# A change to a kernel

A Trainium2 kernel in Tile for eight cores. Each change is traced through the code before it is run; then its result is given, and at the end why.

## The inputs

From the reference program:

~~~python
D_MODEL = 1024
BATCH = 1
SEQ = 2048
DEPTH = 1
POOL_WIDTH = 256
POOL_GROUPS = 4
POOL_WINDOWS = (2, 4, 8, 16)
POOL_GROUP_DIM = POOL_WIDTH // POOL_GROUPS
HGRN_HEADS = 4
HGRN_DK = 64
HGRN_DV = 64
HGRN_WIDTH = HGRN_HEADS * HGRN_DV
HGRN_CHUNK = 64
MIN_F = 1e-20
CONV_WIDTH = 256
CONV_K = 3
DIFF_HEADS = 4
DIFF_DH = 64
DIFF_WIDTH = DIFF_HEADS * 2 * DIFF_DH
Q_BLOCK = 128
N_BRANCH = 4
EPS = 1e-6
NEG = -1e30
IN_SPLITS = (
    POOL_WIDTH, POOL_WIDTH,
    HGRN_HEADS * HGRN_DK, HGRN_HEADS * HGRN_DK, HGRN_WIDTH, HGRN_WIDTH,
    CONV_WIDTH, CONV_WIDTH, CONV_WIDTH, CONV_WIDTH,
    DIFF_WIDTH, DIFF_WIDTH, DIFF_WIDTH, DIFF_WIDTH,
    N_BRANCH * D_MODEL,
)
D_IN = sum(IN_SPLITS)
IN_OFFSETS = tuple(int(v) for v in np.cumsum(IN_SPLITS)[:-1])
kernel_name = "hybrid_pool_hgrn2_conv_diffattn_block"
_drawn_inputs = setup_float32
def setup_float32(seed: int = 0) -> dict:
    key = jax.random.key(0)
    ks = jax.random.split(key, 20)
    def nrm(k, shape, s):
        return jax.random.normal(k, shape, jnp.float32) * s
    D = D_MODEL
    return {
        "x": nrm(ks[0], (BATCH, SEQ, D), 1.0),
        "c": nrm(ks[1], (BATCH, D), 1.0),
        "w_ada": nrm(ks[2], (DEPTH, D, 3 * D), 0.5 * D ** -0.5),
        "b_ada": nrm(ks[3], (DEPTH, 3 * D), 0.02),
        "g_pre": 1.0 + nrm(ks[4], (DEPTH, D), 0.1),
        "g_post": 1.0 + nrm(ks[5], (DEPTH, D), 0.1),
        "w_in": nrm(ks[6], (DEPTH, D, D_IN), D ** -0.5),
        "pool_w": nrm(ks[7], (DEPTH, POOL_GROUPS, POOL_GROUP_DIM, POOL_GROUP_DIM), POOL_GROUP_DIM ** -0.5),
        "pool_scale": 1.0 + nrm(ks[8], (DEPTH, POOL_WIDTH), 0.1),
        "hgrn_lb": nrm(ks[9], (DEPTH, HGRN_HEADS * HGRN_DK), 1.0),
        "hgrn_norm": 1.0 + nrm(ks[10], (DEPTH, HGRN_DV), 0.1),
        "conv_w": nrm(ks[11], (DEPTH, CONV_K, CONV_WIDTH), CONV_K ** -0.5),
        "diff_lam": nrm(ks[12], (DEPTH, 4, DIFF_DH), 0.1),
        "diff_norm": 1.0 + nrm(ks[13], (DEPTH, 2 * DIFF_DH), 0.1),
        "w_merge_pool": nrm(ks[14], (DEPTH, POOL_WIDTH, D), POOL_WIDTH ** -0.5),
        "w_merge_hgrn": nrm(ks[15], (DEPTH, HGRN_WIDTH, D), HGRN_WIDTH ** -0.5),
        "w_merge_conv": nrm(ks[16], (DEPTH, CONV_WIDTH, D), CONV_WIDTH ** -0.5),
        "w_merge_diff": nrm(ks[17], (DEPTH, DIFF_WIDTH, D), DIFF_WIDTH ** -0.5),
        "w_out": nrm(ks[18], (DEPTH, D, D), D ** -0.5),
    }
def setup_float32(seed=0):
    import zlib
    import numpy as np
    out = dict(_drawn_inputs(seed))
    spreads = {}
    factors = {'pool_scale': 4.326, 'hgrn_norm': 3.684, 'diff_lam': 8.0, 'diff_norm': 4.211}
    for name, (base, spread) in spreads.items():
        noise = np.random.default_rng([zlib.crc32(name.encode()), seed]).standard_normal(out[name].shape)
        drawn = base * np.exp(spread * noise) if base else spread * noise
        out[name] = __import__('jax').numpy.asarray(drawn.astype(out[name].dtype))
    for name, factor in factors.items():
        out[name] = (out[name] * factor).astype(out[name].dtype)
    return out
def setup_inputs():
    return {k: jnp.asarray(v).astype(jnp.bfloat16) for k, v in setup_float32(0).items()}
~~~

## The kernel

This version passes the check below. Parts that the changes do not touch are left out, as marked.

~~~python
import contextlib
import numpy as np
import ml_dtypes
import concourse.bass as bass
from concourse import mybir
from concourse.kernels.custom_comms.mesh import (
    tile_mesh_allgather_device,
    tile_mesh_alltoall_device,
)
BF = mybir.dt.bfloat16
F32 = mybir.dt.float32
U8 = mybir.dt.uint8
AF = mybir.ActivationFunctionType
OP = mybir.AluOpType
# ... lines 15 to 18 left out
O_DQ, O_DK, O_DV, O_DG, O_MG = 2560, 3072, 3584, 4096, 4608
def input_shard_spec():
    eight = ("core_a", "core_b", "hbm")
    return {"w_ada": (None, None, eight), "b_ada": (None, eight)}
def _tables():
    s = np.arange(128)[:, None]
    t = np.arange(128)[None, :]
# ... lines 26 to 39 stand in the diff
        rows = slice(64 * (g % 2), 64 * (g % 2) + 64)
# ... lines 41 to 47 stand in the diff
    nc = tc.nc
    V, S, G, T, DMA = nc.vector, nc.scalar, nc.gpsimd, nc.tensor, nc.sync
    ET = mybir.EngineType
    out = outs[0]
    x = ins["x"][0]
    w_in = ins["w_in"][0]
# ... lines 54 to 57 left out
    pid = DMA.partition_id()
    pid_v = V.partition_id()
    def cols(lo, width):
        return w_in[:, lo : lo + width].rearrange("(k p) c -> p k c", p=128)
    def dcols(base, step, width):
        return w_in[:, bass.ds(step + base, width)].rearrange("(k p) c -> p k c", p=128)
    with contextlib.ExitStack() as stack:
        cst = stack.enter_context(tc.sbuf_pool(name="cst", bufs=1))
        big = stack.enter_context(tc.sbuf_pool(name="big", bufs=1))
        wrow = stack.enter_context(tc.sbuf_pool(name="wrow", bufs=3))
        tmp = stack.enter_context(tc.sbuf_pool(name="tmp", bufs=2))
        tm1 = stack.enter_context(tc.sbuf_pool(name="tm1", bufs=1))
        ptp = stack.enter_context(tc.sbuf_pool(name="ptp", bufs=3))
        p_g = stack.enter_context(tc.psum_pool(name="p_g", bufs=2))
        p_mm = stack.enter_context(tc.psum_pool(name="p_mm", bufs=1))
        p_s = stack.enter_context(tc.psum_pool(name="p_s", bufs=2))
        p_pv = stack.enter_context(tc.psum_pool(name="p_pv", bufs=1))
        p_ms = stack.enter_context(tc.psum_pool(name="p_ms", bufs=1))
        stack.enter_context(
            tc.manual_schedule(engines={ET.PE, ET.Activation, ET.DVE, ET.SP, ET.Pool})
        )
        def sync_dep(later, earlier):
            tc.add_manual_dep(
                later.ins, earlier.ins.name,
                mybir.DependencyInfo(mybir.DependencyClass.Sync, mybir.DependencyReason.DATA),
                reason="keep the exchange ahead on the queues",
            )
        def mm_tile(shape=(128, 512), dt=F32):
            return p_mm.tile(list(shape), dt, name="mm", tag="mm")
        def g_tile(shape=(128, 512), dt=F32):
            return p_g.tile(list(shape), dt, name="gt", tag="gt")
        def s_tile(shape=(128, 512), dt=F32):
            return p_s.tile(list(shape), dt, name="sp", tag="sp")
        def ms_tile(shape=(128, 512), dt=F32):
            return p_ms.tile(list(shape), dt, name="ms", tag="ms")
        early = tc.sbuf_pool(name="early", bufs=1)
        ear = early.__enter__()
        def wchunk(lo, n=512):
            t = wrow.tile([128, 8, 512], BF, name="wr", tag="wr")
            i = DMA.dma_start(out=t[:, :, 0:n], in_=cols(lo, n))
            return t, i
        NR = 28
        crow = ear.tile([16, 128], BF, name="crow")
# ... lines 101 to 112 stand in the diff
        xo = cst.tile([128, 2, 1024], BF, name="xo")
        DMA.dma_start(out=xo[:, 0], in_=x[bass.ds(pid * 128, 128), :])
        wd, _ = wchunk(O_DG)
        DMA.dma_start(out=xo[:, 1], in_=x[bass.ds(pid * 128 + 1024, 128), :])
        smr = ear.tile([16, 128], BF, name="smr")
# ... lines 118 to 120 left out
        DMA.dma_start(out=smr[0:2], in_=ins["pool_scale"][0].rearrange("(k p) -> k p", p=128))
        DMA.dma_start(out=smr[2:8], in_=ins["conv_w"][0].rearrange("t (k p) -> (t k) p", p=128))
        DMA.dma_start(out=smr[8:9], in_=ins["diff_norm"][0].unsqueeze(0))
        DMA.dma_start(
            out=smr[9:10].rearrange("a (k p) -> a k p", k=2),
            in_=ins["hgrn_norm"][0].unsqueeze(0).unsqueeze(0).to_broadcast([1, 2, 64]),
        )
        lam_in = cst.tile([128, 4, 64], BF, name="lam_in")
        DMA.dma_start(out=lam_in[:], in_=ins["diff_lam"][0].partition_broadcast(128))
        gpost = ear.tile([1, 1024], BF, name="gpost")
        DMA.dma_start(out=gpost[:], in_=ins["g_post"][0].unsqueeze(0))
        for q in range(2):
            r = slice(64 * q, 64 * q + 64)
            DMA.dma_start(out=pw[r, :, r], in_=ins["pool_w"][0, q::2].rearrange("j c d -> c j d"))
        mhalf = cst.tile([128, 8], F32, name="mhalf")
        G.memset(mhalf[:], -0.5)
        warm = cst.tile([128, 1], F32, name="warm")
        G.memset(warm[:], 1.0)
        G.tensor_tensor(warm[:], warm[:], mhalf[:, 0:1], OP.pow)
        def rpow(o, i):
            G.tensor_tensor(o, i, mhalf[:, 0 : o.shape[1]], OP.pow)
        ones_b = cst.tile([1, 128], BF, name="ones_b")
        V.memset(ones_b[:], 1.0)
        half_sel = cst.tile([128, 2], BF, name="half_sel")
# ... lines 145 to 151 stand in the diff
        cv = cst.tile([128, NR], F32, name="cv")
        V.tensor_copy(cv[:, 0:16], psv[:])
        cth = cst.tile([128, 8], F32, name="cth")
        S.activation(cth[:], cv[:, 0:8], AF.Tanh, scale=0.5)
        c2 = cst.tile([128, 8], BF, name="c2")
        V.scalar_tensor_tensor(c2[:], cth[:], 1.0, cv[:, 0:8], OP.add, OP.mult)
        psm = ms_tile((1, 384))
        for k in range(8):
            T.matmul(psm[:], c2[:, k : k + 1], wada[:, k, 0:384], start=(k == 0), stop=(k == 7))
# ... lines 161 to 166 left out
        HX = big.tile([128, 17, 8, 128], BF, name="HX", tag="hx")
        def row_scale(h):
            junk = ear.tile([128, 1024], BF, name="junk", tag="junk")
            S.activation(junk[:], xo[:, h], AF.Square, accum_out=ssx[:, h : h + 1])
            V.tensor_scalar(rsx[:, h : h + 1], ssx[:, h : h + 1], 1.0 / 1024, EPS, OP.mult, OP.add)
            rpow(rsx[:, h : h + 1], rsx[:, h : h + 1])
            V.tensor_scalar(xn[h][:], xo[:, h], rsx[:, h : h + 1], None, OP.mult)
        def row_send(h):
            ps = s_tile((128, 8, 128), BF)
            for k in range(8):
                T.transpose(ps[:, k], xn[h][:, 128 * k : 128 * k + 128], ident)
            i = V.tensor_copy(xs[h][:], ps[:])
            tile_mesh_allgather_device(
                tc, HX[:, 1 + 8 * h : 9 + 8 * h], xs[h][:], "R p k f -> S p R k f", replica_groups=GROUPS, stream=f"x{h}"
# ... lines 181 to 183 left out
        modi = V.scalar_tensor_tensor(modr[:], psm[:], 0.5, bada[:], OP.mult, OP.add)
        tile_mesh_allgather_device(
            tc, modg[:], modr[:], "R p f -> S p R f", replica_groups=GROUPS, stream="mod"
        )
        wg0, i = wchunk(O_MG)
# ... lines 189 to 197 stand in the diff
            (whg[:, :, 0:64], dcols(O_BQ, pair * 64, 64)),
            (whg[:, :, 64:128], dcols(O_BF, pair * 64, 64)),
            (wvi[:, :, 0:128], dcols(O_DV, pair * 128, 128)),
            (wvi[:, :, 128:160], dcols(O_BI, pid * 32, 32)),
        ):
            sync_dep(DMA.dma_start(out=dst, in_=src), x0)
        row_scale(1)
        mflat = modg[:].rearrange("p r f -> p (r f)")
        psd = ms_tile((128, 16))
        for k in range(16):
            T.matmul(psd[:, k : k + 1], mflat[:, 128 * k : 128 * k + 128], ones_b[:, 0:1], start=True, stop=True)
        shf = cst.tile([128, 8], F32, name="shf")
        V.tensor_copy(shf[:], psd[:, 0:8])
# ... lines 211 to 217 stand in the diff
            out=ramps[:], in_=t_ramps[bass.ds((pid + 7) // 8, 1), :, :].rearrange("a p k -> (a p) k")
# ... lines 219 to 225 stand in the diff
                    hr[:, k, h, 16:144], xs[h][:, k], sc1[:, k : k + 1], shf[:, k : k + 1], OP.mult, OP.add
                )
        V.memset(HX[:, 0, :, 112:128], 0.0)
        def modulate(h):
            for k in range(8):
                blkv = HX[:, 1 + 8 * h : 9 + 8 * h, k, :]
                if k in (2, 5):
                    S.activation(blkv, blkv, AF.Identity, scale=sc1[:, k : k + 1], bias=shf[:, k : k + 1])
                else:
                    V.tensor_scalar(blkv, blkv, sc1[:, k : k + 1], shf[:, k : k + 1], OP.mult, OP.add)
# ... lines 236 to 243 left out
        def channel_constants():
            psv2 = ms_tile((128, 16), BF)
            T.transpose(psv2[:], smr[:], ident[0:16, 0:16])
# ... lines 247 to 251 left out
            V.tensor_reduce(ls[:], lp[:], AX.X, OP.add)
            S.activation(ls[:], ls[:], AF.Exp)
            V.scalar_tensor_tensor(nlam[:], ls[:, 1:2], -0.2, ls[:, 0:1], OP.add, OP.subtract)
            V.tensor_tensor(gpr[:], mflat[:, 2048:3072], gpost[:], OP.mult)
            for c in range(2):
                pg = ms_tile()
                T.matmul(pg[:], ones_b[:], gpr[:, 512 * c : 512 * c + 512], start=True, stop=True)
                S.copy(gp[:, 512 * c : 512 * c + 512], pg[:])
        sg = {n: cst.tile([128, 4 if n == "d" else 2, 2, 128], BF, name=f"sg_{n}") for n in "abcd"}
        tht = [cst.tile([128, 2, 8, 128], BF, name=f"tht{b}") for b in range(4)]
        yp = cst.tile([128, 2, 2, 128], BF, name="yp")
        yc = cst.tile([128, 2, 2, 128], BF, name="yc")
        pooled = cst.tile([128, 2, 2, 128], BF, name="pooled")
        def row_mm(ps, w, m, halo):
            for k in range(8):
                T.matmul(
                    ps, w[:, k, 128 * m : 128 * m + 128],
                    hr[:, k, :, (0 if halo else 16) : 144],
# ... lines 270 to 274 left out
        def silu_gate(w, m, name, j):
            ps = g_tile((128, 2, 2, 128))
            for q in range(2):
                yield from row_mm(ps[:, q], w, m + q, False)
            th = tmp.tile([128, 2, 2, 128], BF, name="thg", tag="thg")
            S.activation(th[:], ps[:], AF.Tanh, scale=0.5)
            V.scalar_tensor_tensor(sg[name][:, j : j + 2], th[:], 1.0, ps[:], OP.add, OP.mult)
            charge(0.6)
        def mgate(w, b, m0):
            for q in range(2):
                ps = g_tile((128, 2, 2, 128))
                for j in range(2):
                    yield from row_mm(ps[:, j], w, 2 * q + j, False)
# ... lines 288 to 291 left out
        def pool_branch(w):
            for j in range(2):
# ... lines 294 to 299 left out
                for lev in range(4 if j else 2):
                    d = 1 << lev
                    nxt = tm1.tile([128, 2, 144], F32, name=f"pl{lev}", tag=f"pl{lev}")
                    lo = 2 * d - 1
# ... lines 304 to 306 left out
                for q in range(2):
                    rows = slice(64 * q, 64 * q + 64)
# ... lines 309 to 313 left out
                    rt = tmp.tile([128, 16], F32, name="rt", tag="rt")
# ... lines 315 to 322 left out
        def conv_branch(w1, w2):
            for j in range(2):
# ... lines 325 to 327 left out
                S.copy(cx[:], px[:])
                pc = g_tile((128, 2, 144))
                yield from row_mm(pc[:], w2, 2 + j, True)
# ... lines 331 to 334 left out
                V.scalar_tensor_tensor(y[:], z[:, :, 15:143], cv[:, 20 + j : 21 + j], y[:], OP.mult, OP.add)
                V.scalar_tensor_tensor(y[:], z[:, :, 16:144], cv[:, 22 + j : 23 + j], y[:], OP.mult, OP.add)
                pb = g_tile((128, 2, 128))
                yield from row_mm(pb[:], w2, j, False)
                y2 = tm1.tile([128, 2, 128], F32, name="cy2", tag="cy2")
                V.scalar_tensor_tensor(y2[:], pb[:], 0.5, y[:], OP.mult, OP.mult)
                V.tensor_tensor(yc[:, j], y2[:], sg["c"][:, j], OP.mult)
# ... lines 342 to 351 left out
        def gates():
            yield from silu_gate(wd, 0, "d", 0)
            yield from silu_gate(wd, 2, "d", 2)
            yield from mgate(wg0, 0, 0)
            yield "halo"
            prefetch()
            yield from mgate(chunks[0], 0, 4)
            prefetch()
            yield from pool_branch(chunks[1])
            yield from silu_gate(chunks[1], 2, "a", 0)
            prefetch()
            pool_out()
            yield from silu_gate(chunks[2], 0, "b", 0)
            prefetch()
            yield from silu_gate(chunks[4], 0, "c", 0)
            yield from conv_branch(chunks[2], chunks[3])
# ... lines 368 to 370 left out
            for n, (b, m0) in enumerate(((2, 0), (2, 4), (1, 0), (1, 4), (3, 0), (3, 4))):
                yield from mgate(chunks[5 + n], b, m0)
                prefetch()
        clock = {"pe": 0.0, "dve": 0.0}
        def charge(cost):
            clock["dve"] = max(clock["dve"], clock["pe"]) + cost
        gate = gates()
        def fill(n):
            for _ in range(n):
                if next(gate, "end") in ("halo", "end"):
                    return False
            return True
        fill(4)
        channel_constants()
        while fill(1):
            pass
        prefetch()
        modulate(0)
# ... lines 389 to 396 stand in the diff
        qksum = cst.tile([128, 4], F32, name="qksum")
        def proj_qk(c):
            ps = s_tile()
            for k in range(8):
                T.matmul(ps[:], wqk[:, k], hcol(k, 4 * c, 4), start=(k == 0), stop=(k == 7))
            S.copy(qa[0:64, 512 * c : 512 * c + 512], ps[0:64])
            V.tensor_copy(ka[0:64, 512 * c : 512 * c + 512], ps[64:128])
            sq = tmp.tile([128, 512], BF, name="sqk", tag="sqk")
            S.activation(sq[:], ps[:], AF.Square)
            return sq
        def norm_qk(c, sq):
            pn = ms_tile((2, 512))
            T.matmul(pn[:], half_sel[:], sq[:], start=True, stop=True)
            V.tensor_reduce(qksum[0:2, c : c + 1], pn[:], AX.X, OP.max)
        def proj_v(b2):
            ps = p_pv.tile([128, 2, 160], F32, name="vps", tag=f"pv{b2 % 2}")
            for b in range(2):
                for k in range(8):
                    T.matmul(
                        ps[:, b], HX[:, 1 + 2 * b2 + b, k, :], wvi[:, k], start=(k == 0), stop=(k == 7)
                    )
            S.copy(v1[:, 2 * b2 : 2 * b2 + 2, 0:128], ps[:, :, 0:128])
            V.tensor_copy(vi[:, 2 * b2 : 2 * b2 + 2], ps[:, :, 128:160])
        early.__exit__(None, None, None)
        hg_pool = tc.sbuf_pool(name="hgp", bufs=1, reuse_waits="tile")
        hgp = hg_pool.__enter__()
        qs = hgp.tile([128, 1024], BF, name="qs")
        ff = hgp.tile([128, 1024], F32, name="ff", tag="ffri")
        def proj_hg(c):
            ps = mm_tile()
            for k in range(8):
                T.matmul(ps[:], whg[:, k], hcol(k, 4 * c, 4), start=(k == 0), stop=(k == 7))
            th = tmp.tile([128, 512], F32, name="thh", tag="thh")
            S.activation(th[:], ps[:], AF.Tanh, scale=0.5)
            rows = slice(64 * (c // 2), 64 * (c // 2) + 64)
            cs = slice(512 * (c % 2), 512 * (c % 2) + 512)
            V.scalar_tensor_tensor(qs[rows, cs], th[0:64], 1.0, ps[0:64], OP.add, OP.mult)
            V.tensor_scalar(ff[rows, cs], th[64:128], 0.5, 0.5, OP.mult, OP.add)
# ... lines 435 to 444 left out
        for h in range(2):
            V.tensor_copy(
                hr[:, :, h, 0:16].unsqueeze(1), HX[:, bass.ds(pid_v + 8 * h, 1), :, 112:128]
            )
        V.memset(qa[64:65, :], 0.0)
# ... lines 450 to 453 left out
        def att_max(i):
            L = 128 * (i + 1)
            nch = (L + 511) // 512
            for c in range(nch):
                n = min(512, L - 512 * c)
                ps = s_tile()
                last = c == nch - 1
                T.matmul(
                    ps[:, 0:n], qa[0:64, 128 * i : 128 * i + 128], ka[0:64, 512 * c : 512 * c + n],
                    start=True, stop=not last,
                )
                if last:
                    T.matmul(ps[:, n - 128 : n], ident, neg, start=False, stop=True)
                V.tensor_reduce(mx[:, i, c : c + 1], ps[:, 0:n], AX.X, OP.max)
        def att_row(g):
            nm = tmp.tile([128, 4], BF, name="nm", tag="nm")
            V.tensor_reduce(nm[:], mx[:, 4 * g : 4 * g + 4, 0 : g + 1], AX.X, OP.max, negate=True)
            ps = ms_tile((1, 512))
            for b in range(4):
                T.matmul(ps[:, 128 * b : 128 * b + 128], nm[:, b : b + 1], ident, start=True, stop=True)
            S.copy(qa[64:65, 512 * g : 512 * g + 512], ps[:])
        def att_scores(g, kb):
            lo = max(0, 128 * kb - 512 * g)
            diag = kb >= 4 * g
            ps = s_tile()
            T.matmul(
                ps[:, lo:512], ka[:, 128 * kb : 128 * kb + 128], qa[:, 512 * g + lo : 512 * g + 512],
                start=True, stop=not diag,
            )
            if diag:
                T.matmul(ps[:, lo : lo + 128], ident, negt, start=False, stop=True)
            pt = ptp.tile([128, 512], BF, name="pt", tag="pt")
            S.activation(pt[:, lo:512], ps[:, lo:512], AF.Exp, scale=0.125)
            return pt
        def att():
            steps = [(g, kb) for g in range(4) for kb in range(4 * g + 4)]
            nxt = att_scores(*steps[0])
            for n, (g, kb) in enumerate(steps):
# ... lines 492 to 497 left out
                lo = max(0, 128 * kb - 512 * g)
                for b in range(lo // 128, 4):
                    T.matmul(
                        pv[b // 2][:, b % 2], pt[:, 128 * b : 128 * b + 128], v1[:, kb],
                        start=(kb == 0 and b % 2 == 0), stop=(kb == 4 * g + b), skip_group_check=True,
                    )
                if kb == 4 * g + 3:
                    rc = tmp.tile([128, 4], F32, name="rc", tag="rc")
                    for j in range(2):
                        V.reciprocal(rc[:, 2 * j : 2 * j + 2], pv[j][:, :, 128])
                        r = (4 * g + 2 * j) % 8
                        V.tensor_tensor(
                            ysend[g // 2][:, r : r + 2, 0:128],
                            pv[j][:, :, 0:128],
                            rc[:, 2 * j : 2 * j + 2].unsqueeze(2).to_broadcast([128, 2, 128]),
                            OP.mult,
                        )
# ... lines 515 to 532 stand in the diff
            V.tensor_scalar(kk[:], ff[:], -1.0, 1.0, OP.mult, OP.add)
            yield ("d", 0.6)
            V.tensor_scalar(ff[:], ff[:], 1e-20, None, OP.max)
            fw = hgp.tile([128, 1024], F32, name="fw", tag="fwst")
            yield ("p", 0.0, clock["dve"])
            S.copy(blk(fw, 2, 0, 1), blk(ff, 2, 0, 1))
            S.copy(blk(rv, 2, 0, 1), blk(ff, 2, 1, 2))
            yield ("d", 0.6)
            V.tensor_tensor(blk(fw, 2, 1, 2), blk(ff, 2, 1, 2), blk(ff, 2, 0, 1), OP.mult)
            u = hgp.tile([128, 1024], F32, name="u", tag="uds")
            yield ("w", 1.5)
            S.copy(blk(u, 4, 0, 2), blk(rv, 4, 0, 2))
            yield ("d", 0.4)
            V.tensor_scalar(blk(u, 4, 2, 4), blk(fw, 4, 2, 4), 1e-37, None, OP.max)
            ri = hgp.tile([128, 1024], F32, name="ri", tag="ffri")
# ... lines 548 to 551 left out
            q4 = hgp.tile([128, 1024], BF, name="q4")
            k4 = hgp.tile([128, 1024], BF, name="k4")
            yield ("d", 0.6)
            V.tensor_tensor(blk(q4, 4, 0, 2), blk(qs, 4, 0, 2), blk(ri, 4, 0, 2), OP.mult)
            yield ("d", 0.6)
            V.tensor_tensor(blk(q4, 4, 2, 4), blk(qs, 4, 2, 4), blk(u, 4, 2, 4), OP.mult)
            yield ("d", 0.6)
            V.tensor_tensor(blk(k4, 4, 0, 2), blk(kk, 4, 0, 2), blk(u, 4, 0, 2), OP.mult)
            yield ("d", 0.6)
            V.tensor_tensor(blk(k4, 4, 2, 4), blk(kk, 4, 2, 4), blk(ri, 4, 2, 4), OP.mult)
            def double(L):
                n = 2 * L
                yield ("d", 0.6)
                V.tensor_tensor(
                    blk(rv, n, 0, L), blk(rv, n, 0, L),
                    blk(fw, n, n - 1, n).to_broadcast([128, 1024 // n, L]), OP.mult,
                )
                yield ("d", 0.6)
                V.tensor_tensor(
                    blk(fw, n, L, n), blk(fw, n, L, n),
                    blk(fw, n, L - 1, L).to_broadcast([128, 1024 // n, L]), OP.mult,
                )
            def cross(L, m):
                n = 2 * L
                yield ("d", 0.6)
# ... lines 577 to 692 stand in the diff
                    T.transpose(pt2[:, b], ot[:, 128 * b : 128 * b + 128], ident[0:32, 0:32])
                r = (4 * g) % 8
                V.tensor_copy(ysend[g // 2][:, r : r + 4, 128:160], pt2[:])
        hg = hgrn()
        hg_next = [next(hg)]
        hold = [0.0]
        def pump():
            while hg_next[0] is not None:
                kind, cost = hg_next[0][:2]
                if kind == "d":
                    if clock["dve"] > clock["pe"] + 0.7:
                        return
                    clock["dve"] = max(clock["dve"], clock["pe"]) + cost
                elif kind == "w":
                    if clock["pe"] < hold[0]:
                        return
                elif kind == "q":
                    clock["dve"] = max(clock["dve"], clock["pe"] + 0.2) + cost
                else:
                    if clock["pe"] < hg_next[0][2] + 0.5:
                        return
                    clock["pe"] += cost
                hg_next[0] = next(hg, None)
                if hg_next[0] is not None and hg_next[0][0] == "w":
                    hold[0] = clock["pe"] + hg_next[0][1]
        def step(us):
            clock["pe"] += us
            pump()
        sq2 = proj_qk(2)
# ... lines 722 to 730 left out
        V.tensor_copy(idf[:], ident[0:2, 0:2])
        step(2.6)
        proj_v(5)
        pq = ms_tile((1, 2))
        T.matmul(pq[:], qkm[:], idf[:], start=True, stop=True)
        qkr = cst.tile([1, 2], F32, name="qkr")
        V.tensor_copy(qkr[:], pq[:])
        V.tensor_tensor(qkr[:, 0:1], qkr[:, 0:1], qkr[:, 1:2], OP.mult)
        safe = cst.tile([1, 1], mybir.dt.int32, name="safe")
        V.tensor_scalar(safe[:], qkr[:, 0:1], 480.0 * 480.0, None, OP.is_le)
        step(2.6)
# ... lines 742 to 755 stand in the diff
            done = next(at, "end") == "end"
            step(0.53)
            if done:
                break
            if fill(1):
                clock["pe"] += 0.52
        while hg_next[0] is not None:
            pump()
            fill(1)
            clock["pe"] += 0.52
        for h in range(2):
# ... lines 767 to 785 stand in the diff
                for m in range(4):
                    col = 128 * (4 * m4 + m)
                    for k in range(n):
                        T.matmul(
                            ps[:, m], wm[:, wm_at[b] + k, col : col + 128], y[:, k],
                            start=(k == 0), stop=(k == n - 1),
                        )
                dst = mg[h][:, 4 * m4 : 4 * m4 + 4]
                gt = tht[b][:, h, 4 * m4 : 4 * m4 + 4]
                if first:
                    V.scalar_tensor_tensor(dst, gt, 1.0, ps[:], OP.add, OP.mult)
                else:
                    t = tmp.tile([128, 4, 128], BF, name="mt", tag="mt")
                    V.scalar_tensor_tensor(t[:], gt, 1.0, ps[:], OP.add, OP.mult)
                    V.tensor_tensor(dst, dst, t[:], OP.add)
                yield
# ... lines 802 to 812 stand in the diff
            sh = late.tile([128, 8, 32], F32, name="sh", tag="sh")
            V.tensor_tensor(sh[:], yr[h][:, :, 128:160], yr[h][:, :, 128:160], OP.mult)
            V.tensor_reduce(rs[:, 4:8], sh[:].rearrange("p (e a) v -> p e (a v)", a=2), AX.X, OP.add)
# ... lines 816 to 822 stand in the diff
                yr[h][:, :, 128:160].rearrange("p (e a) v -> p e a v", a=2),
                rs[:, 4:8].unsqueeze(2).unsqueeze(3).to_broadcast([128, 4, 2, 32]),
                OP.mult,
            )
            yield
            pst = ms_tile((128, 6, 128), BF)
            for j in range(6):
                T.transpose(pst[:, j], on[:, j], ident)
            V.scalar_tensor_tensor(yd[h][:], pst[:, 0:4], ngd[:], sg["d"][:, :, h], OP.mult, OP.mult)
# ... lines 832 to 861 stand in the diff
            for c in range(2):
                for m in range(8):
                    T.matmul(po[c][:], mg[h][:, m], wo[:, m, 512 * c : 512 * c + 512], start=(m == 0), stop=(m == 7))
                junk = late.tile([128, 512], BF, name="junk", tag="junk")
                S.activation(junk[:], po[c][:], AF.Square, accum_out=s2[:, c : c + 1])
            rr = late.tile([128, 1], F32, name="rr", tag="rr")
            V.tensor_tensor(rr[:], s2[:, 0:1], s2[:, 1:2], OP.add)
# ... lines 869 to 878 stand in the diff
                tc, ro[:, h], res[:], "R p f -> S p R f", replica_groups=GROUPS, stream=f"o{h}"
            )
            DMA.dma_start(
                out=out[0, 1024 * h : 1024 * h + 1024, :].rearrange("(r p) c -> p r c", p=128), in_=ro[:, h]
            )
~~~

## The check

Each version is built for the chip and then run in the instruction-level simulator with its race detector on. The run must end, and the outputs must be finite and agree with the reference within bounds. A version can fail by a data race, a semaphore race, a deadlock, NaN or inf, wrong values, a read of memory that it has not written, or a refusal by the build. The simulator fills memory that was never written with NaN and refuses most reads of bytes that still belong to an earlier tile. Tile gives a tile its slot at its first write; tiles of one tag take their slots in the order in which the code first writes them, while other ready work may be reordered; a deadlock over slots is found when the kernel is built.

## Change 1, to the kernel above

~~~diff
--- before.py
+++ after.py
@@ -26,14 +26,12 @@
     m4 = ((s // 4 == t // 4) & (s <= t)).astype(np.uint8)
     m8 = ((s // 8 == t // 8) & (s % 8 < 4) & (t % 8 >= 4)).astype(np.uint8)
     m16 = ((s // 16 == t // 16) & (s % 16 < 8) & (t % 16 >= 8)).astype(np.uint8)
-    masks = np.stack([m4, m8, m16], 1)
+    m32 = ((s // 32 == t // 32) & (s % 32 < 16) & (t % 32 >= 16)).astype(np.uint8)
+    masks = np.stack([m4, m8, m16, m32], 1)
     bf = ml_dtypes.bfloat16
     neg = np.where(t > s, -1e30, 0.0).astype(bf)
     negt = np.where(s > t, -1e30, 0.0).astype(bf)
     ident = np.eye(128).astype(bf)
-    own = np.zeros((128, 8, 32), bf)
-    for n in range(8):
-        own[16 * n : 16 * n + 16, n, :] = 1
     winv = np.zeros((128, 2), np.float32)
     ramp = np.zeros((2, 128, 2, 16), np.float32)
     for g, w in enumerate((2, 4, 8, 16)):
@@ -41,7 +39,7 @@
         winv[rows, g // 2] = 1.0 / w
         ramp[0, rows, g // 2, :] = 1.0 / np.minimum(np.arange(16) + 1, w)
         ramp[1, rows, g // 2, :] = 1.0 / w
-    table = np.concatenate([ident, neg, negt, own.reshape(128, 256)], 1)
+    table = np.concatenate([ident, neg, negt], 1)
     ramps = np.concatenate([np.broadcast_to(winv, (2, 128, 2)), ramp.reshape(2, 128, 32)], 2)
     return masks, table, np.ascontiguousarray(ramps)
 def kernel(tc, ins, outs):
@@ -101,12 +99,11 @@
         S.dma_start(out=crow[0:8], in_=ins["c"][0].rearrange("(k p) -> k p", p=128))
         wada = wrow.tile([128, 8, 512], BF, name="wr", tag="wr")
         DMA.dma_start(out=wada[:, :, 0:384], in_=ins["w_ada"][0].rearrange("(k p) c -> p k c", p=128))
-        table = cst.tile([128, 640], BF, name="table")
+        table = cst.tile([128, 384], BF, name="table")
         S.dma_start(out=table[:], in_=t_table[:, :])
         ident = table[:, 0:128]
         neg = table[:, 128:256]
         negt = table[:, 256:384]
-        own = table[:, 384:640].rearrange("p (n v) -> p n v", n=8)
         S.dma_start(out=crow[8:16], in_=ins["g_pre"][0].rearrange("(k p) -> k p", p=128))
         bada = ear.tile([1, 384], BF, name="bada")
         S.dma_start(out=bada[:], in_=ins["b_ada"][0].unsqueeze(0))
@@ -145,7 +142,7 @@
         V.memset(half_sel[:], 0.0)
         V.memset(half_sel[0:64, 0:1], 1.0)
         V.memset(half_sel[64:128, 1:2], 1.0)
-        v1 = cst.tile([128, 16, 129], BF, name="v1")
+        v1 = cst.tile([128, 16, 129], BF, name="v1", tag="v1")
         V.memset(v1[:, :, 128:129], 1.0)
         psv = ms_tile((128, 16), BF)
         T.transpose(psv[:], crow[:], ident[0:16, 0:16])
@@ -189,9 +186,9 @@
         sync_dep(i, modi)
         x0 = row_send(0)
         pair = pid // 2
-        wqk = cst.tile([128, 8, 128], BF, name="wqk")
-        whg = cst.tile([128, 8, 128], BF, name="whg")
-        wvi = cst.tile([128, 8, 160], BF, name="wvi")
+        wqk = cst.tile([128, 8, 128], BF, name="wqk", tag="wqk")
+        whg = cst.tile([128, 8, 128], BF, name="whg", tag="whg")
+        wvi = cst.tile([128, 8, 160], BF, name="wvi", tag="wvi")
         for dst, src in (
             (wqk[:, :, 0:64], dcols(O_DQ, pid * 64, 64)),
             (wqk[:, :, 64:128], dcols(O_DK, pid * 64, 64)),
@@ -211,7 +208,7 @@
         sc1 = cst.tile([128, 8], F32, name="sc1")
         V.scalar_tensor_tensor(sc1[:], psd[:, 8:16], 1.0, cv[:, 8:16], OP.add, OP.mult)
         x1 = row_send(1)
-        masks = cst.tile([128, 3, 128], U8, name="masks")
+        masks = cst.tile([128, 4, 128], U8, name="masks")
         sync_dep(DMA.dma_start(out=masks[:], in_=t_masks[:, :, :]), x1)
         ramps = cst.tile([128, 34], F32, name="ramps")
         DMA.dma_start(
@@ -219,7 +216,7 @@
         )
         winv = ramps[:, 0:2]
         ramp = ramps[:, 2:34].rearrange("p (k t) -> p k t", k=2)
-        hr = cst.tile([128, 8, 2, 144], BF, name="hr")
+        hr = cst.tile([128, 8, 2, 144], BF, name="hr", tag="hr")
         for k in range(8):
             for h in range(2):
                 V.tensor_scalar(
@@ -389,8 +386,8 @@
         early_open = True
         def hcol(k, blk, n):
             return HX[:, 1 + blk : 1 + blk + n, k, :]
-        qa = cst.tile([65, 2048], BF, name="qa")
-        ka = cst.tile([65, 2048], BF, name="ka")
+        qa = cst.tile([65, 2048], BF, name="qa", tag="qa")
+        ka = cst.tile([65, 2048], BF, name="ka", tag="ka")
         V.memset(ka[64:65, :], 1.0)
         vi = cst.tile([128, 16, 32], BF, name="vi")
         mx = cst.tile([128, 16, 4], F32, name="mx")
@@ -515,18 +512,13 @@
                     charge(1.1)
         A = hgp.tile([128, 16, 128], BF, name="A")
         G.memset(A[:], 0.0)
-        sst = hgp.tile([128, 65, 32], BF, name="sst")
+        sst = hgp.tile([128, 8, 32], BF, name="sst")
         rv = hgp.tile([128, 1024], F32, name="rv")
         def blk(t, n, a, b):
             return t[:].rearrange("p (m n) -> p m n", n=n)[:, :, a:b]
         G.memset(blk(rv, 2, 1, 2), 1.0)
         V.memset(sst[0:64, 0], 0.0)
-        vx = [hgp.tile([128, 8, 8, 32], BF, name=f"vx{h}") for h in range(2)]
-        def spread(h):
-            for b in range(8):
-                G.tensor_tensor(
-                    vx[h][:, b], vi[:, 8 * h + b].unsqueeze(1).to_broadcast([128, 8, 32]), own, OP.mult
-                )
+        dec = hgp.tile([64, 32, 16], F32, name="dec")
         def hgrn():
             kk = hgp.tile([128, 1024], BF, name="kk")
             yield ("d", 0.6)
@@ -577,116 +569,102 @@
                 V.tensor_tensor(blk(m, n, 0, L), blk(kk, n, 0, L), blk(rv, n, 0, L), OP.mult)
                 yield ("d", 0.6)
                 V.tensor_tensor(blk(m, n, L, n), blk(qs, n, L, n), blk(fw, n, L, n), OP.mult)
+            freed = [0.0, 0.0]
             def score(g, lev, lt, rt, dep):
                 rows = slice(64 * (g // 2), 64 * (g // 2) + 64)
-                yield ("p", 0.3, max(dep, freed[g % 2]))
+                L = 2 << lev
+                yield ("p", 0.3 if lev < 4 else 0.2, max(dep, freed[g % 2]))
                 ps = mm_tile() if g % 2 else ms_tile()
+                psv = ps[:].rearrange("p (b t) -> p b t", b=4)
                 for b in range(4):
-                    cs = slice(512 * (g % 2) + 128 * b, 512 * (g % 2) + 128 * b + 128)
-                    T.matmul(ps[:, 128 * b : 128 * b + 128], lt[rows, cs], rt[rows, cs], start=True, stop=True)
-                pend = ps
-                yield ("q", 0.6)
-                V.copy_predicated(
-                    A[:, 4 * g : 4 * g + 4],
-                    masks[:, lev].unsqueeze(1).to_broadcast([128, 4, 128]),
-                    pend[:].rearrange("p (b t) -> p b t", b=4),
-                )
-                freed[g % 2] = clock["dve"]
-            freed = [0.0, 0.0]
+                    c0 = 512 * (g % 2) + 128 * b
+                    if lev < 4:
+                        T.matmul(psv[:, b], lt[rows, c0 : c0 + 128], rt[rows, c0 : c0 + 128], start=True, stop=True)
+                        continue
+                    for lo in range(0, 128, 2 * L):
+                        T.matmul(
+                            psv[lo : lo + L, b, lo + L : lo + 2 * L],
+                            lt[rows, c0 + lo : c0 + lo + L], rt[rows, c0 + lo + L : c0 + lo + 2 * L],
+                            start=True, stop=True,
+                        )
+                if lev < 4:
+                    yield ("q", 0.6)
+                    V.copy_predicated(
+                        A[:, 4 * g : 4 * g + 4], masks[:, lev].unsqueeze(1).to_broadcast([128, 4, 128]), psv
+                    )
+                    freed[g % 2] = clock["dve"]
+                else:
+                    for lo in range(0, 128, 2 * L):
+                        S.copy(
+                            A[lo : lo + L, 4 * g : 4 * g + 4, lo + L : lo + 2 * L],
+                            psv[lo : lo + L, :, lo + L : lo + 2 * L],
+                        )
+                    freed[g % 2] = clock["pe"] + 0.8
             def scores(lev, lt, rt):
                 dep = clock["dve"]
                 for g in range(4):
                     yield from score(g, lev, lt, rt, dep)
-            x8 = hgp.tile([128, 1024], BF, name="x8")
-            x16 = hgp.tile([128, 1024], BF, name="x16")
+            xl = [hgp.tile([128, 1024], BF, name=f"x{n}") for n in range(5)]
             qin = hgp.tile([128, 1024], BF, name="qin")
             kout = hgp.tile([128, 1024], BF, name="kout")
-            def chain(L, m):
-                yield from double(L)
-                yield from cross(2 * L, m)
-            def ends():
-                yield from double(8)
-                yield ("d", 1.14)
-                V.tensor_tensor(kout[:], kk[:], rv[:], OP.mult)
-                marks["kout"] = clock["dve"]
-                yield ("d", 1.14)
-                V.tensor_tensor(qin[:], qs[:], fw[:], OP.mult)
-            marks = {}
-            yield from chain(2, x8)
-            yield from scores(0, k4, q4)
-            yield from chain(4, x16)
-            yield from scores(1, x8, x8)
-            yield from ends()
-            dec = hgp.tile([128, 128], F32, name="dec")
-            for src in range(2):
-                for dst in range(2):
-                    G.tensor_copy(
-                        dec[64 * dst : 64 * dst + 64, 64 * src : 64 * src + 64],
-                        fw[64 * src : 64 * src + 64].rearrange("p (m n) -> p m n", n=16)[:, :, 15],
-                    )
-            G.memset(dec[:, 0:1], 0.0)
-            yield ("p", 0.9, max(marks["kout"], freed[0]))
+            prev = (k4, q4)
+            for n in range(5):
+                yield from double(2 << n)
+                yield from cross(4 << n, xl[n])
+                yield from scores(n, *prev)
+                prev = (xl[n], xl[n])
+            yield from double(64)
+            yield ("d", 1.14)
+            V.tensor_tensor(kout[:], kk[:], rv[:], OP.mult)
+            koutt = clock["dve"]
+            yield ("d", 1.14)
+            V.tensor_tensor(qin[:], qs[:], fw[:], OP.mult)
+            for half in range(2):
+                G.tensor_copy(
+                    dec[:, :, 8 * half : 8 * half + 8],
+                    fw[64 * half : 64 * half + 64]
+                    .rearrange("p (m n) -> p m n", n=128)[:, :, 127]
+                    .unsqueeze(1).to_broadcast([64, 32, 8]),
+                )
+            G.memset(dec[:, :, 0:1], 0.0)
+            yield from scores(5, *prev)
+            yield ("p", 0.9, max(koutt, freed[0]))
             psk = ms_tile((128, 8, 128), BF)
             for b in range(8):
                 T.transpose(psk[:, b], kout[:, 128 * b : 128 * b + 128], ident)
             kot = hgp.tile([128, 8, 128], BF, name="kot")
             S.copy(kot[:], psk[:])
-            kott = clock["pe"] + 2.0
-            for g in range(2):
-                yield from score(g, 2, x16, x16, 0.0)
-            ds = hgp.tile([128, 16, 128], F32, name="ds", tag="uds")
-            for h in range(2):
-                for b4 in range(2):
-                    n = 2 * h + b4
-                    yield ("p", 0.6, max(kott, freed[n % 2]))
-                    ps = mm_tile((128, 4, 8, 16)) if n % 2 else ms_tile((128, 4, 8, 16))
-                    for b in range(4):
-                        blkn = 4 * b4 + b
-                        for vh in range(2):
-                            T.matmul(
-                                ps[64 * vh : 64 * vh + 64, b],
-                                kot[:, blkn, 64 * h : 64 * h + 64],
-                                vx[h][:, blkn, :, 16 * vh : 16 * vh + 16],
-                                start=True, stop=True,
-                            )
-                    n0 = 64 * h + 32 * b4
-                    S.copy(ds[:, :, n0 : n0 + 32], ps[:].rearrange("p b n v -> p v (b n)"))
-                    freed[n % 2] = clock["pe"] + 1.2
-            dst = clock["pe"] + 1.2
-            for g in range(2, 4):
-                yield from score(g, 2, x16, x16, 0.0)
-            yield ("p", 0.0, dst)
-            st = hgp.tile([128, 16, 128], BF, name="st", tag="fwst")
-            for v in range(16):
-                yield ("d", 0.32)
-                V.tensor_tensor_scan(st[:, v], dec[:], ds[:, v], 0.0, OP.mult, OP.add)
-            scanned = clock["dve"]
-            for vh in range(2):
-                vr = slice(64 * vh, 64 * vh + 64)
-                vc = slice(16 * vh, 16 * vh + 16)
-                yield ("d", 0.6)
-                V.tensor_copy(sst[0:64, 1:65, vc], st[vr, :, 0:64].rearrange("p v n -> p n v"))
-                yield ("p", 0.0, scanned)
-                S.copy(sst[64:128, 0:64, vc], st[vr, :, 63:127].rearrange("p v n -> p n v"))
-            ready = max(clock["pe"] + 1.2, clock["dve"])
+            yield ("p", 0.9, max(clock["pe"] + 1.6, freed[1]))
+            ps = mm_tile((64, 16, 32))
+            for n in range(16):
+                T.matmul(
+                    ps[:, n], kot[:, n % 8, 64 * (n // 8) : 64 * (n // 8) + 64], vi[:, n], start=True, stop=True
+                )
+            ds = hgp.tile([64, 32, 16], F32, name="ds")
+            S.copy(ds[:], ps[:].rearrange("p n v -> p v n"))
+            yield ("p", 0.0, clock["pe"] + 0.8)
+            st = hgp.tile([64, 32, 16], BF, name="st")
+            yield ("d", 1.2)
+            V.tensor_tensor_scan(
+                st[:].rearrange("p v n -> p (v n)"), dec[:].rearrange("p v n -> p (v n)"),
+                ds[:].rearrange("p v n -> p (v n)"), 0.0, OP.mult, OP.add,
+            )
+            yield ("d", 0.35)
+            V.tensor_copy(sst[0:64, 1:8], st[:, :, 0:7].rearrange("p v n -> p n v"))
+            yield ("d", 0.35)
+            V.tensor_copy(sst[64:128], st[:, :, 7:15].rearrange("p v n -> p n v"))
+            ready = clock["dve"]
             for g in range(4):
                 rows = slice(64 * (g // 2), 64 * (g // 2) + 64)
-                yield ("p", 1.5, ready)
-                po = mm_tile((32, 512))
+                yield ("p", 0.6, ready)
+                po = mm_tile((32, 4, 128))
                 for b in range(4):
-                    T.matmul(
-                        po[:, 128 * b : 128 * b + 128], vi[:, 4 * g + b], A[:, 4 * g + b],
-                        start=(b == 0), stop=False, skip_group_check=True,
-                    )
-                for n in range(32):
-                    nn = 32 * (g % 2) + n
-                    T.matmul(
-                        po[:, 16 * n : 16 * n + 16], sst[rows, nn], qin[rows, 16 * nn : 16 * nn + 16],
-                        start=False, stop=True, skip_group_check=True,
-                    )
+                    nn = (4 * g + b) % 8
+                    T.matmul(po[:, b], vi[:, 4 * g + b], A[:, 4 * g + b], start=True, stop=False)
+                    T.matmul(po[:, b], sst[rows, nn], qin[rows, 128 * nn : 128 * nn + 128], start=False, stop=True)
                 ot = tmp.tile([32, 512], BF, name="ot", tag="ot")
-                S.activation(ot[:], po[:], AF.Copy, scale=0.5)
-                ready = clock["pe"] + 1.3
+                S.activation(ot[:], po[:].rearrange("p b t -> p (b t)"), AF.Copy, scale=0.5)
+                ready = clock["pe"] + 0.9
                 yield ("p", 0.3, ready)
                 pt2 = ms_tile((128, 4, 32), BF)
                 for b in range(4):
@@ -742,14 +720,22 @@
         for b2 in range(6, 8):
             proj_v(b2)
             step(2.6)
-        spread(0)
-        spread(1)
         is_safe = nc.values_load(safe[:], engines=(ET.PE, ET.Activation, ET.DVE), min_val=0, max_val=1)
         with tc.If(is_safe == 0, preferred_fallthrough_block=False):
             for g in range(4):
                 for i in range(4 * g, 4 * g + 4):
                     att_max(i)
                 att_row(g)
+        wm = big.tile([128, 10, 1024], BF, name="wm", tag="hx")
+        names = ("w_merge_pool", "w_merge_hgrn", "w_merge_conv", "w_merge_diff")
+        wm_at = (0, 2, 4, 6)
+        def load_merge(b):
+            n = ins[names[b]].shape[1] // 128
+            DMA.dma_start(
+                out=wm[:, wm_at[b] : wm_at[b] + n], in_=ins[names[b]][0].rearrange("(k p) d -> p k d", p=128)
+            )
+        for b in (0, 2, 1, 3):
+            load_merge(b)
         at = att()
         while True:
             pump()
@@ -767,19 +753,9 @@
             tile_mesh_alltoall_device(tc, yr[h][:], ysend[h][:], replica_groups=GROUPS, stream=f"y{h}")
         hg_pool.__exit__(None, None, None)
         late = stack.enter_context(tc.sbuf_pool(name="late", bufs=1, reuse_waits="tile"))
-        wm = late.tile([128, 10, 1024], BF, name="wm")
         wo = late.tile([128, 8, 1024], BF, name="wo")
-        names = ("w_merge_pool", "w_merge_hgrn", "w_merge_conv", "w_merge_diff")
-        wm_at = (0, 2, 4, 6)
-        def load_merge(b):
-            n = ins[names[b]].shape[1] // 128
-            S.dma_start(
-                out=wm[:, wm_at[b] : wm_at[b] + n], in_=ins[names[b]][0].rearrange("(k p) d -> p k d", p=128)
-            )
-        for b in (0, 2, 1, 3):
-            load_merge(b)
-        S.dma_start(out=wo[:], in_=ins["w_out"][0].rearrange("(k p) d -> p k d", p=128))
-        mg = [late.tile([128, 8, 128], BF, name=f"mg{h}") for h in range(2)]
+        DMA.dma_start(out=wo[:], in_=ins["w_out"][0].rearrange("(k p) d -> p k d", p=128))
+        mg = [cst.tile([128, 8, 128], BF, name=f"mg{h}", tag=("wqk", "whg")[h]) for h in range(2)]
         def merge(b, y, n, h, first):
             for m4 in range(2):
                 ps = mm_tile((128, 4, 128)) if m4 else s_tile((128, 4, 128))
@@ -802,11 +778,11 @@
         yd = [late.tile([128, 4, 128], BF, name=f"yd{h}") for h in range(2)]
         yh = [late.tile([128, 2, 128], BF, name=f"yh{h}") for h in range(2)]
         def receive(h):
-            od = late.tile([128, 4, 128], F32, name="od", tag="od")
+            od = cst.tile([128, 4, 128], F32, name="od", tag="qa")
             V.scalar_tensor_tensor(
                 od[:], yr[h][:, 1:8:2, 0:128], nlam[:], yr[h][:, 0:8:2, 0:128], OP.mult, OP.add
             )
-            sq = late.tile([128, 4, 128], F32, name="sq", tag="sq")
+            sq = cst.tile([128, 4, 128], F32, name="sq", tag="ka")
             V.tensor_tensor(sq[:], od[:], od[:], OP.mult)
             rs = late.tile([128, 8], F32, name="rs", tag="rs")
             V.tensor_reduce(rs[:, 0:4], sq[:], AX.X, OP.add)
@@ -816,7 +792,7 @@
             V.tensor_scalar(rs[:, 0:4], rs[:, 0:4], 1.0 / 128, EPS, OP.mult, OP.add)
             V.tensor_scalar(rs[:, 4:8], rs[:, 4:8], 1.0 / 64, EPS, OP.mult, OP.add)
             rpow(rs[:], rs[:])
-            on = late.tile([128, 6, 128], BF, name="on", tag="on")
+            on = cst.tile([128, 6, 128], BF, name="on", tag="wvi")
             V.tensor_tensor(on[:, 0:4], od[:], rs[:, 0:4].unsqueeze(2).to_broadcast([128, 4, 128]), OP.mult)
             V.tensor_tensor(
                 on[:, 4:6].rearrange("p a (b c d) -> p (a b) c d", b=2, c=2),
@@ -832,30 +808,33 @@
             V.scalar_tensor_tensor(yh[h][:], pst[:, 4:6], ngh[:], sg["b"][:, :, h], OP.mult, OP.mult)
         def tail_steps():
             rcv = [receive(0), receive(1)]
-            for b, y in ((0, yp), (2, yc)):
-                for h in range(2):
-                    yield from merge(b, y[:, :, h], 2, h, b == 0)
+            for _ in range(4):
+                yield
             for h in range(2):
                 next(rcv[h])
-                yield
+                yield from merge(0, yp[:, :, h], 2, h, True)
             for h in range(2):
+                yield from merge(2, yc[:, :, h], 2, h, False)
                 next(rcv[h], None)
-                yield
             for h in range(2):
                 yield from merge(1, yh[h], 2, h, False)
             yield "last"
             for h in range(2):
                 yield from merge(3, yd[h], 4, h, False)
         ts = tail_steps()
+        left = 0
         while True:
             more = fill(2)
+            left += 2
             if next(ts, "last") == "last" or not more:
                 break
+        print("tail: more", more, left)
         while fill(1):
-            pass
+            left += 1
+        print("tail: left", left)
         for _ in ts:
             pass
-        ro = big.tile([128, 2, 8, 1024], BF, name="ro", tag="hx")
+        ro = late.tile([128, 2, 8, 1024], BF, name="ro")
         for h in range(2):
             po = [s_tile(), g_tile()]
             s2 = late.tile([128, 2], F32, name="s2", tag="s2")
@@ -869,10 +848,10 @@
             V.tensor_scalar(rr[:], rr[:], 0.25 / 1024, EPS, OP.mult, OP.add)
             rpow(rr[:], rr[:])
             V.tensor_scalar(rr[:], rr[:], 0.5, None, OP.mult)
-            res = late.tile([128, 1024], BF, name=f"res{h}", tag=("od", "sq")[h])
+            res = cst.tile([128, 1024], BF, name=f"res{h}", tag=("qa", "ka")[h])
             for c in range(2):
                 cs = slice(512 * c, 512 * c + 512)
-                t = late.tile([128, 512], F32, name="ft", tag="ft")
+                t = cst.tile([128, 512], F32, name="ft", tag="v1")
                 V.scalar_tensor_tensor(t[:], po[c][:], rr[:], gp[:, cs], OP.mult, OP.mult)
                 V.tensor_tensor(res[:, cs], t[:], xo[:, h, cs], OP.add)
             tile_mesh_allgather_device(
~~~

### Trace

1. The diff, hunk by hunk.
- `_tables`: adds `m32`, so `masks` holds 4 levels; `own` is dropped and `table` is [128,384].
- `table` tile: 640 to 384 columns; the `own` view is removed.
- `v1`, `wqk`, `whg`, `wvi`, `hr`, `qa`, `ka`: explicit tags in `cst` (bufs=1).
- `masks` tile: 3 to 4 levels.
- `hgp`: `sst` becomes [128,8,32], `vx`/`spread` go, `dec` is [64,32,16].
- `hgrn`: `score` gets levels 4 and 5 (rectangular matmuls, ACT copies); five `xl` tiles; state per 128-block; one scan of 512; new output loop.
- `spread` calls removed; `wm` moves to `big`, tag `hx`, loaded on SP before `att()`.
- `late`: `wm` and its loads leave; `wo` loads from SP; `mg` takes tags `wqk`/`whg`.
- `receive`: `od` on tag `qa`, `sq` on `ka`, `on` on `wvi`.
- `tail_steps`: receives and merges interleaved; prints added; `ro` in `late`.
- Final loop: `res` on `qa`/`ka`, `ft` on `v1`.

2. Masks and levels. `L = 2 << lev`. Level 1 gives L=4, matching `m8` (`s % 8 < 4`); level 3 gives L=16, matching `m32`. The loop runs `double(2 << n)`, `cross(4 << n, xl[n])`, `scores(n, *prev)`. At n=0 it scores k4/q4 with `m4`. At n=1 it scores `xl[0]`, built with L=4. At n=4 it scores `xl[3]`, built with L=32, and level 4 has L=32. After `double(64)`, level 5 uses `xl[4]`, L=64. The ladder is consistent.

3. Levels 4 and 5 as operands. Level 4 has lo = 0 and 64: output partitions 0:32 and 64:96, columns 32:64 and 96:128. Level 5 has lo = 0: partitions 0:64, columns 64:128. Is unwritten PSUM read? `S.copy` reads exactly `psv[lo : lo + L, :, lo + L : lo + 2 * L]`, the written rectangles. Partition starts 0 and 64 are legal column-tile positions by the Trainium skill's tensor engine page. The rest of `A` comes from `G.memset(A[:], 0.0)` and, at levels 0 to 3, from `V.copy_predicated`. Closed.

4. State path. `dec[:, v, 8*half+b]` takes `fw` at column 127 of block b, the whole-block decay after `double(64)`. `ps` is [64,16,32] fp32 = 2048 bytes, one bank. Each `ps[:, n]` is a single start/stop matmul, so a later start clears bits but not data, as the Trainium skill's PSUM page says, and no partial sum is lost. The scan runs over (v, n) with `dec[:, :, 0:1]` zeroed, so every v restarts at n=0. `sst[0:64, 1:8]` takes states 0..6, `sst[64:128]` takes 7..14, and `sst[0:64, 0]` is memset. Block 8 therefore gets the state after block 7, which is right.

5. Output loop. `po[:, b]` opens with start=True, then the `sst` matmul accumulates before the next b opens. Only one group is open at once. Closed.

6. Space. In `hgp`: `vx` -8192, `sst` -3648, `dec` +1536, tag `uds` -4096, separate `ds` +2048, `st` +1024, three more x tiles +6144; net -5184 bytes. In `late`: `wm` -20480, `ro` +32768, `mg` -4096, `od`/`sq`/`ft` -6144, `on` -1536; net +512. The printed `hgp` tiles formerly summed to about 55.9 KB, and `late` now sums to about 54.3 KB. `cst` shrinks by 384. Every reuse fits: `on` 1536 in `wvi` 2560, `od` 2048 in `qa` 4096, `ft` 2048 in `v1` 4128.

7. `wm` on tag `hx`. Its first write waits for the last reads of `HX`, which are in `proj_v(7)` and the earlier `hr` copy. Both precede `load_merge` in the code. `ro` no longer shares the tag. Closed.

8. `mg` on `wqk`/`whg`: last reads are in `proj_qk` and `proj_hg`, long before the merges. `od` then `res0` on `qa`: `od` is read only by DVE before the yield in `receive`. Closed.

9. `on` on tag `wvi`, one slot. `receive` has a single yield, after `on` is written and before `T.transpose(pst[:, j], on[:, j], ident)`. Thus `next(rcv[0])` writes on0, and its readers come only at the second `next(rcv[0], None)`. `next(rcv[1])` writes on1, needing the slot of on0. Does the new order put something between them that cannot move?

10. The new order by hand:
- h=0: first half of receive 0 (on0); `merge(0, ..., 0)`: s_tile, then mm_tile.
- h=1: first half of receive 1, where DVE's write of on1 waits for PE's transposes of on0; then `merge(0, ..., 1)`: s_tile (m4=0), mm_tile (m4=1).
- second loop, h=0: `merge(2, ..., 0)`: s_tile, mm_tile; only then `next(rcv[0], None)` with the transposes.

11. PE walks on. For `merge(0, ..., 1)`, its mm slot was held by `merge(0, ..., 0)`, whose eviction is on DVE ahead of on1; available. Its own eviction `V.scalar_tensor_tensor(dst, gt, 1.0, ps[:], OP.add, OP.mult)` is on DVE behind on1. Then `merge(2, ..., 0)`, m4=0: `p_s` has two slots, and the one of `merge(0, ..., 0)` is free. At m4=1 `mm_tile` is needed again, and `p_mm` has bufs=1. That slot is held by `merge(0, ..., 1)`, m4=1, until its DVE eviction.

12. The cycle: DVE's on1 write waits for PE's transposes of on0. Those follow `merge(2, ..., 0)` m4=1 on PE. That matmul waits for the DVE eviction of `merge(0, ..., 1)` m4=1, which follows the on1 write on DVE. Can order be escaped? `tc.manual_schedule(engines={ET.PE, ET.Activation, ET.DVE, ET.SP, ET.Pool})` names both engines; its name points to written order, though its definition is not printed.

13. Did the old order hold the same cycle? Formerly all merges of branches 0 and 2 came before the receives. Between on1 and the transposes stood only yields, filled with gate work. The printed old tail put no DVE PSUM eviction by a merge there, so PE could reach the transposes. The two-trip use of one `on` slot was harmless then, and the interleaving makes it fatal. The `fill` pieces do not reorder `ts`, and draining with `for _ in ts` keeps the same sequence.

14. Remaining places: `ft` on `v1` is rewritten per c after its DVE read, and `v1` is last read in `att`. `res1` on `ka` follows sq1. The prints act at build time only.

15. Weighing: arithmetic, space and operand checks closed. The slot cycle of `on` (tag `wvi`) with `mm` does not depend on timing, only on PE and DVE keeping the written order. It should surface while the kernel is built, before any value is compared. The forecast is a deadlock; the one uncertainty is whether DVE's evictions could be moved ahead of the on1 write.

Verdict before the run: it deadlocks (chance of passing: 8 in 100).

### Result

The version deadlocked.

~~~text
concourse.bass_interp.DeadlockException: Deadlock detected!
Tile mm_2167 (needed by I-2168, InstMatmult from kernel.py::765) is waiting for a slot of tag 'mm' (without tag= or offset=, a tile's tag is its name) of pool 'p_mm' (bufs=1); all of that tag's slots are held by mm_2145.
Tile on_2132 (needed by I-2133, InstTensorTensor from kernel.py::796) is waiting for a slot of tag 'wvi' of pool 'cst' (bufs=1); all of that tag's slots are held by on_2097.
If the tiles on a line above must be live at the same time, raise bufs= for their tag or give some of them another tag.
Core 0, ins I-2134, InstTensorTensor from kernel.py::797 deadlocked waiting for instruction I-2133, InstTensorTensor from kernel.py::796 to start in instruction I-2134
Core 0, ins I-2144, InstTensorScalarPtr from kernel.py::772 deadlocked waiting for instruction I-2134, InstTensorTensor from kernel.py::797 to start in instruction I-2144
Core 0, ins I-2154, InstTensorScalarPtr from kernel.py::772 deadlocked waiting for instruction I-2144, InstTensorScalarPtr from kernel.py::772 to start in instruction I-2154
Core 0, ins I-2165, InstTensorScalarPtr from kernel.py::775 deadlocked waiting for instruction I-2154, InstTensorScalarPtr from kernel.py::772 to start in instruction I-2165
Core 0, ins I-2166, InstTensorTensor from kernel.py::776 deadlocked waiting for instruction I-2165, InstTensorScalarPtr from kernel.py::775 to complete in instruction I-2166
Core 0, ins I-2169, InstMatmult from kernel.py::765 deadlocked waiting for instruction I-2168, InstMatmult from kernel.py::765 to start in instruction I-2169
Core 0, ins I-2170, InstMatmult from kernel.py::765 deadlocked waiting for instruction I-2169, InstMatmult from kernel.py::765 to start in instruction I-2170
Core 0, ins I-2172, InstMatmult from kernel.py::765 deadl
~~~

## Trying a fix

Step 12 found this cycle. `on_2132`, written by I-2133, waits for `on_2097` in slot `wvi`; `mm_2167`, needed by I-2168, waits for `mm_2145`, whose eviction I-2154 stands behind I-2133. The message's tail is cut. Giving the second `on` another finished slot keeps the interleaving.

~~~diff
--- before.py
+++ after.py
@@ -793,5 +793,5 @@
             V.tensor_scalar(rs[:, 4:8], rs[:, 4:8], 1.0 / 64, EPS, OP.mult, OP.add)
             rpow(rs[:], rs[:])
-            on = cst.tile([128, 6, 128], BF, name="on", tag="wvi")
+            on = cst.tile([128, 6, 128], BF, name="on", tag=("wvi", "v1")[h])
             V.tensor_tensor(on[:, 0:4], od[:], rs[:, 0:4].unsqueeze(2).to_broadcast([128, 4, 128]), OP.mult)
             V.tensor_tensor(
~~~

The second `on` now waits only for the reads of `v1` in `att`, all earlier in the code, so DVE can reach the merge evictions. Its 1536 bytes fit the 4128 of `v1`, and `ft` takes that slot only after the second transposes. Space stays the same. The remaining risk is a fault hidden behind the deadlock, in the rewritten state path, in `wm` on `hx` or in `ro` in `late`; the code shows none. Chance of passing: 85 in 100.

The patched version passed the check.

The run confirms that a second slot for `on` breaks the cycle and that the rest of the change passes with it; no run tested its other hunks alone, and the patched version was not run on a chip. The patch cures the fault and keeps the interleaving. It gives up little: `ft` now also waits for the transposes of the second `on`, which already come earlier in the code. No other place needs mending.

## Why change 1 failed

With bufs=1 a tile's first write waits for the readers of the previous holder. If a reader on another engine is queued behind a wait for work that stands after that write, neither engine can move. The rule comes from the message and the code; the message also shows DVE holding written order. Before the change `on` already had one slot, but no merge of branches 0 or 2 stood between the second write and the first transposes.

On a chip. The build stops while the instructions are being ordered, so no program exists and nothing reaches a chip.

The trace in hindsight. Steps 9 to 12 decided it, and they hold. The message also settles the doubt in steps 12 and 15 whether DVE could move evictions ahead of the second `on` write: its later DVE instructions wait in written order.

The sums in step 6 recount correctly: net -5184 bytes in `hgp` and +512 in `late`.

Step 13's `PE could reach the transposes` rests partly on left-out lines, the end of `mgate` and the yields of `row_mm`; the starting kernel's pass supports it. Steps 2 to 5, on the new score levels and the state path, are borne out by the patched version, which keeps those lines and passes.

To carry over. When a reordering moves work between a generator's two halves, list each tile that the first half writes and the second half reads, and whose tag has fewer slots than there are trips open at once. Then check whether the work now in between, on the reading engine, waits for anything, a freed slot or a result, that comes only behind the later trip's blocked write on the other engine. Where both engines keep the written order, that is a deadlock.
